# A change to a kernel

A Trainium2 kernel in Tile for eight cores. Each change is traced through the code before it is run; then its result is given, and at the end why.

## The inputs

From the reference program:

~~~python
D_MODEL = 1024
BATCH = 1
SEQ = 2048
DEPTH = 1
CTX_LEN = 256
GRID_W = 64
D_CONV = D_MODEL
CONV_K = 3
D_LSTM = D_MODEL
N_HEADS = 8
HEAD_DIM = D_LSTM // N_HEADS
CHUNK = 64
EPS = 1e-6
F_BIAS_LO = 3.0
F_BIAS_HI = 6.0
STATE_COLS = 3 * D_LSTM + 4 * N_HEADS
N_IN = STATE_COLS + 2 * D_LSTM + 4 * D_CONV + 2 * D_MODEL
kernel_name = "hybrid_conv_mlstm_prefix_block"
_drawn_inputs = setup_float32
def setup_float32(seed: int = 0) -> dict:
    key = jax.random.key(0)
    ks = jax.random.split(key, 17)
    nrm = lambda k, shape, s: jax.random.normal(k, shape, jnp.float32) * s
    b_in = nrm(ks[8], (DEPTH, N_IN), 0.02)
    f_bias = jnp.linspace(F_BIAS_LO, F_BIAS_HI, N_HEADS, dtype=jnp.float32)
    og = 3 * D_LSTM
    b_in = b_in.at[:, og + N_HEADS:og + 2 * N_HEADS].add(f_bias)
    b_in = b_in.at[:, og + 3 * N_HEADS:og + 4 * N_HEADS].add(f_bias)
    return {
        "x": nrm(ks[0], (BATCH, SEQ, D_MODEL), 1.0),
        "c": nrm(ks[1], (BATCH, D_MODEL), 1.0),
        "ctx": nrm(ks[2], (BATCH, CTX_LEN, D_MODEL), 1.0),
        "c_ctx": nrm(ks[3], (D_MODEL,), 1.0),
        "w_ada": nrm(ks[4], (DEPTH, D_MODEL, 3 * D_MODEL), 0.5 * D_MODEL ** -0.5),
        "b_ada": nrm(ks[5], (DEPTH, 3 * D_MODEL), 0.02),
        "g_norm": 1.0 + nrm(ks[6], (DEPTH, D_MODEL), 0.02),
        "w_in": nrm(ks[7], (DEPTH, D_MODEL, N_IN), D_MODEL ** -0.5),
        "b_in": b_in,
        "w_conv": nrm(ks[9], (DEPTH, CONV_K, D_CONV), CONV_K ** -0.5),
        "b_conv": nrm(ks[10], (DEPTH, D_CONV), 0.02),
        "g_head": 1.0 + nrm(ks[11], (DEPTH, D_LSTM), 0.02),
        "w_pa": nrm(ks[12], (DEPTH, D_CONV, D_MODEL), D_CONV ** -0.5),
        "w_pb": nrm(ks[13], (DEPTH, D_LSTM, D_MODEL), D_LSTM ** -0.5),
        "w_out": nrm(ks[14], (DEPTH, D_MODEL, D_MODEL), D_MODEL ** -0.5),
        "b_out": nrm(ks[15], (DEPTH, D_MODEL), 0.02),
        "g_final": 1.0 + nrm(ks[16], (D_MODEL,), 0.02),
    }
def setup_float32(seed=0):
    import zlib
    import numpy as np
    out = dict(_drawn_inputs(seed))
    spreads = {}
    factors = {'ctx': 55.024,
     'c_ctx': 63.592,
     'b_ada': 3.985,
     'g_norm': 8.0,
     'b_conv': 200.0,
     'g_head': 200.0,
     'b_out': 200.0,
     'g_final': 21.858,
     'w_pb': 5.897}
    for name, (base, spread) in spreads.items():
        noise = np.random.default_rng([zlib.crc32(name.encode()), seed]).standard_normal(out[name].shape)
        drawn = base * np.exp(spread * noise) if base else spread * noise
        out[name] = __import__('jax').numpy.asarray(drawn.astype(out[name].dtype))
    for name, factor in factors.items():
        out[name] = (out[name] * factor).astype(out[name].dtype)
    return out
def setup_inputs():
    return {k: jnp.asarray(v).astype(jnp.bfloat16) for k, v in setup_float32(0).items()}
~~~

## The kernel

This version passes the check below. Parts that the changes do not touch are left out, as marked.

~~~python
import concourse.bass as bass
from concourse import mybir
from concourse.libnrt import PhysicalAddress, get_dma_mask_from_physical, logical_to_physical_core_id
BF = mybir.dt.bfloat16
HF = mybir.dt.float16
F32 = mybir.dt.float32
ACT = mybir.ActivationFunctionType
ALU = mybir.AluOpType
RG = [list(range(8))]
SC = 128.0 ** -0.5
EPS = 1e-6
NEG = -1.0e30
def input_shard_spec():
    return {"w_ada": (None, None, ("core_a", "core_b", "hbm")), "ctx": (None, ("core_a", "core_b", "hbm"), None)}
def kernel(tc, ins, outs):
    nc = tc.nc
    out = outs[0]
    V, S, G, T, SP = nc.vector, nc.scalar, nc.gpsimd, nc.tensor, nc.sync
    def sync_dep(a, b):
        tc.add_manual_dep(
            a.ins,
            b.ins.name,
            mybir.DependencyInfo(mybir.DependencyClass.Sync, mybir.DependencyReason.DATA),
            reason="pace",
        )
    def after(a, b):
        tc.add_manual_dep(
            a.ins,
            b.ins.name,
            mybir.DependencyInfo(mybir.DependencyClass.NoSync, mybir.DependencyReason.DATA),
            reason="order",
        )
        return a
    def gather_at_rank0(dsts, srcs, stream):
        with tc.collective(replica_groups=RG, shared_outs=dsts, sems=len(dsts), stream=stream) as cc:
            for arm in tc.SwitchCoreId([mybir.EngineType.Pool], n=128):
                rank = arm.logical % 8
                ids = [logical_to_physical_core_id(arm.logical - rank + r) for r in range(8)]
                to = PhysicalAddress.from_phys(ids[0])
                for dst, src, sem in zip(dsts, srcs, cc.sems):
                    cc.remote_dma(
                        dst[:, rank, :], src, remote_sem=sem, pid=to.pnc, routing_id=to.rid,
                        dma_engine_mask=get_dma_mask_from_physical(ids[rank], ids[0]),
                    )
                if rank == 0:
                    inc = sum(bin(get_dma_mask_from_physical(ids[r], ids[0])).count("1") for r in range(8))
                    for dst, sem in zip(dsts, cc.sems):
                        cc.wait_inc(sem, inc, acquire=[dst])
    class Chain:
        def __init__(self, eng, names):
            self.eng, self.names, self.last, self.on = eng, names, None, False
        def __getattr__(self, n):
            f = getattr(self.eng, n)
            if n not in self.names:
                return f
            def call(*a, **k):
                i = f(*a, **k)
                if self.on:
                    if self.last is not None:
                        after(i, self.last)
                    self.last = i
                return i
            return call
    T = Chain(T, ("matmul", "transpose"))
    V = Chain(V, ("tensor_copy", "tensor_scalar", "tensor_tensor", "scalar_tensor_tensor"))
    S = Chain(S, ("activation", "copy"))
    def ordered(on):
        for e in (T, V, S):
            e.on, e.last = on, None
    def exchange(dst, src, stream, **pat):
        with tc.collective(replica_groups=RG, shared_outs=[dst], sems=1, stream=stream) as cc:
            (recv,) = cc.sems
            inc = cc.remote_dma_broadcast_einops(dst, src, remote_sem=recv, **pat)
            cc.wait_inc(recv, inc, acquire=[dst])
    import contextlib
    with contextlib.ExitStack() as st:
        P = st.enter_context(tc.sbuf_pool(name="P", bufs=1))
        HX = st.enter_context(tc.sbuf_pool(name="HX", bufs=1))
        R1 = st.enter_context(tc.sbuf_pool(name="R1", bufs=1))
        R3 = st.enter_context(tc.sbuf_pool(name="R3", bufs=1))
        R4 = st.enter_context(tc.sbuf_pool(name="R4", bufs=1))
        R5 = st.enter_context(tc.sbuf_pool(name="R5", bufs=1))
        R2 = st.enter_context(tc.sbuf_pool(name="R2", bufs=1))
        W = st.enter_context(tc.sbuf_pool(name="W", bufs=2))
        PS = st.enter_context(tc.psum_pool(name="PS", bufs=4))
        PT = st.enter_context(tc.psum_pool(name="PT", bufs=2))
        PO = st.enter_context(tc.psum_pool(name="PO", bufs=2))
        DR = st.enter_context(tc.tile_pool(name="DR", bufs=1, space=bass.MemoryType.DRAM))
        def mm_ps():
            return PS.tile([128, 512], F32, name="mm")
        K = 1024
        hx = [HX.tile([128, 8, 8, 128], HF, name=f"hx{r}", offset=16 * r * K) for r in range(2)]
        wad = R1.tile([128, 8, 384], BF, name="wad", offset=0)
        xgc = [R1.tile([128, 8, 128], HF, name=f"xgc{e}", offset=(8 + 2 * e) * K) for e in range(2)]
        hc = R1.tile([128, 8, 256], HF, name="hc", offset=24 * K)
        erow = P.tile([16, 128], BF, name="erow")
        erow2 = P.tile([32, 128], BF, name="erow2")
        xoc = R1.tile([32, 1024], BF, name="xoc", offset=18 * K)
        xo = P.tile([128, 2, 1024], BF, name="xo")
        junk1 = P.tile([1, 2], F32, name="junk1")
        V.memset(junk1[:], 0.0)
        S.activation(out=junk1[:, 1:2], in_=junk1[:, 0:1], func=ACT.Tanh)
        S.dma_start(out=erow[8:16, :], in_=ins["c_ctx"].rearrange("(r n) -> r n", n=128))
        S.dma_start(out=xoc[:], in_=ins["ctx"][0])
        SP.dma_start(out=erow[0:8, :], in_=ins["c"].rearrange("a (r n) -> (a r) n", n=128))
        wa = ins["w_ada"][0].rearrange("(k p) n -> p k n", p=128)
        SP.dma_start(out=wad[:, 0:4, :], in_=wa[:, 0:4, :])
        SP.dma_start(out=wad[:, 4:8, :], in_=wa[:, 4:8, :])
        SP.dma_start(out=erow2[0:24, :], in_=ins["b_ada"].rearrange("a (r n) -> (a r) n", n=128))
        SP.dma_start(out=erow2[24:32, :], in_=ins["g_norm"].rearrange("a (r n) -> (a r) n", n=128))
        pid_a = S.partition_id()
        for r in range(2):
            S.dma_start(out=xo[:, r, :], in_=ins["x"][0, bass.ds(pid_a * 128 + r * 1024, 128), :])
        pid = SP.partition_id()
        pid_v = V.partition_id()
        own = bass.ds(pid * 128, 128)
        wi = ins["w_in"][0].rearrange("(k p) n -> p k n", p=128)
        wkv = R3.tile([128, 8, 260], BF, name="wkv", offset=0)
        wg32 = P.tile([128, 8, 32], BF, name="wg32")
        SP.dma_start(out=wkv[:, 0:4, 0:128], in_=wi[:, 0:4, bass.ds(1024 + pid * 128, 128)])
        identf = P.tile([128, 128], F32, name="identf")
        G.memset(identf[:], 1.0)
        G.affine_select(out=identf[:], in_=identf[:], pattern=[[-1, 128]], compare_op=ALU.is_equal, fill=0.0, base=0, channel_multiplier=1)
        ident = P.tile([128, 128], BF, name="ident")
        G.tensor_copy(out=ident[:], in_=identf[:])
        identh = P.tile([128, 128], HF, name="identh")
        G.tensor_copy(out=identh[:], in_=identf[:])
        onesf = P.tile([128, 128], F32, name="onesf")
        G.memset(onesf[:], 1.0)
        onesb = P.tile([128, 128], BF, name="onesb")
        G.memset(onesb[:], 1.0)
        mhalf = P.tile([128, 8], F32, name="mhalf")
        G.memset(mhalf[:], -0.5)
        tri = []
        for d, sg in ((0, 1), (1, -1)):
            t_ = P.tile([128, 128], F32, name=f"tri{d}")
            G.affine_select(out=t_[:], in_=onesf[:], pattern=[[sg, 128]], compare_op=ALU.is_ge, fill=0.0, base=0, channel_multiplier=-sg)
            tri.append(t_)
        adag = P.tile([128, 8, 6], F32, name="adag")
        ss = P.tile([128, 4], F32, name="ss")
        rstd = P.tile([128, 4], F32, name="rstd")
        dgx = R3.tile([128, 3, 128], HF, name="dgx", offset=5 * K)
        junkA = R1.tile([128, 1024], BF, name="junkA", offset=28 * K)
        cc = tc.collective(replica_groups=RG, shared_outs=[adag[:]] + [t[:] for t in xgc] + [t[:] for t in hx], sems=7, stream="x")
        cc_ = cc.__enter__()
        def send(i, dst, src):
            inc = cc_.remote_dma_broadcast_einops(dst, src, remote_sem=cc_.sems[i], repeat="R p f -> S p R f")
            cc_.wait_inc(cc_.sems[i], inc, acquire=[dst])
        def square(col, np_, src):
            S.activation(out=junkA[0:np_, :], in_=src, func=ACT.Square, accum_out=ss[0:np_, col:col + 1])
        def var(col, np_):
            V.tensor_scalar(out=rstd[0:np_, col:col + 1], in0=ss[0:np_, col:col + 1], scalar1=1.0 / 1024, scalar2=EPS, op0=ALU.mult, op1=ALU.add)
        def power(col, np_):
            return G.tensor_tensor(out=rstd[0:np_, col:col + 1], in0=rstd[0:np_, col:col + 1], in1=mhalf[0:np_, 0:1], op=ALU.pow)
        def diag(col, np_):
            V.tensor_scalar(out=dgx[0:np_, col, 0:np_], in0=identf[0:np_, 0:np_], scalar1=rstd[0:np_, col:col + 1], scalar2=None, op0=ALU.mult)
        ordered(True)
        eps_ = PT.tile([128, 16], BF, name="sm")
        T.transpose(eps_[:], erow[:], ident[0:16, 0:16])
        th = P.tile([128, 16], F32, name="th")
        S.activation(out=th[:], in_=eps_[:], func=ACT.Tanh, scale=0.5)
        square(2, 32, xoc[:])
        ccol = P.tile([128, 16], F32, name="ccol")
        V.tensor_copy(out=ccol[:], in_=eps_[:])
        scf = P.tile([128, 16], F32, name="scf")
        scv = P.tile([128, 4, 8], BF, name="scv")
        s2 = lambda i: scv[:, i:i + 2, :].rearrange("p a b -> p (a b)")
        V.scalar_tensor_tensor(out=s2(0), in0=th[:], scalar=1.0, in1=ccol[:], op0=ALU.add, op1=ALU.mult)
        V.scalar_tensor_tensor(out=scf[:], in0=th[:], scalar=1.0, in1=ccol[:], op0=ALU.add, op1=ALU.mult)
        V.tensor_tensor(out=s2(2), in0=scf[:], in1=s2(0), op=ALU.subtract)
        var(2, 32)
        power(2, 32)
        diag(2, 32)
        aps = PT.tile([128, 3, 4], F32, name="sm")
        for k in range(8):
            for j in range(3):
                T.matmul(aps[:, j, :], lhsT=wad[:, k, j * 128:(j + 1) * 128], rhs=scv[:, :, k], start=(k == 0 and j == 0), stop=(k == 7 and j == 2))
        adt = P.tile([128, 3, 4], F32, name="adt")
        V.tensor_scalar(out=adt[:], in0=aps[:], scalar1=0.5, scalar2=None, op0=ALU.mult)
        adao = P.tile([128, 6], F32, name="adao")
        adao_i = V.tensor_tensor(out=adao[:].rearrange("p (a b) -> p a b", b=2), in0=adt[:, :, 0:2], in1=adt[:, :, 2:4], op=ALU.add)
        send(0, adag[:], adao[:])
        sync_dep(SP.dma_start(out=wkv[:, 4:8, 0:128], in_=wi[:, 4:8, bass.ds(1024 + pid * 128, 128)]), adao_i)
        sync_dep(SP.dma_start(out=wkv[:, :, 128:256], in_=wi[:, :, bass.ds(2048 + pid * 128, 128)]), adao_i)
        sync_dep(SP.dma_start(out=wg32[:], in_=wi[:, :, 3072:3104]), adao_i)
        bkv = P.tile([128, 256], BF, name="bkv")
        SP.dma_start(out=bkv[:, 0:128], in_=ins["b_in"][0:1, bass.ds(1024 + pid * 128, 128)].broadcast_to([128, 128]))
        SP.dma_start(out=bkv[:, 128:256], in_=ins["b_in"][0:1, bass.ds(2048 + pid * 128, 128)].broadcast_to([128, 128]))
        bg32 = P.tile([128, 32], BF, name="bg32")
        SP.dma_start(out=bg32[:], in_=ins["b_in"][0:1, 3072:3104].broadcast_to([128, 32]))
        brow = P.tile([30, 128], BF, name="brow")
        SP.dma_start(out=brow[0:3, :], in_=ins["b_in"][0, 0:3072].rearrange("(r n) -> r n", n=1024)[:, own])
        SP.dma_start(out=brow[3:9, :], in_=ins["b_in"][0, 3104:3104 + 6144].rearrange("(r n) -> r n", n=1024)[:, own])
        SP.dma_start(out=brow[9:12, :], in_=ins["w_conv"][0][:, own])
        SP.dma_start(out=brow[12:13, :], in_=ins["b_conv"][:, own])
        SP.dma_start(out=brow[13:14, :], in_=ins["g_head"][:, own])
        SP.dma_start(out=brow[14:30, :], in_=ins["b_in"][0, 9248:11296].rearrange("(r n) -> r n", n=128))
        square(0, 128, xo[:, 0, :])
        cps = [PO.tile([128, 2, 130], F32, name="o") for _ in range(2)]
        for k in range(8):
            T.matmul(cps[k // 4][:, 0, (k % 4) * 32:(k % 4 + 1) * 32], lhsT=xoc[:, k * 128:(k + 1) * 128], rhs=dgx[0:32, 2, 0:32], start=True, stop=True)
        bgp = PT.tile([128, 32], BF, name="sm")
        T.transpose(bgp[:], erow2[:], ident[0:32, 0:32])
        ecol = P.tile([128, 32], F32, name="ecol")
        S.copy(out=ecol[:], in_=bgp[:])
        square(1, 128, xo[:, 1, :])
        var(0, 128)
        after(power(0, 128), cc_.last_trigger)
        diag(0, 128)
        xps = {}
        def diag_x(r):
            for e in range(2):
                xps[r, e] = mm_ps()
                for k in range(4):
                    T.matmul(xps[r, e][:, k * 128:(k + 1) * 128], lhsT=xo[:, r, (4 * e + k) * 128:(4 * e + k + 1) * 128], rhs=dgx[:, r, :], start=True, stop=True)
        diag_x(0)
        adab = P.tile([128, 24, 2], F32, name="adab")
        V.tensor_tensor(
            out=adab[:], in0=adag[:].rearrange("p r (j c) -> p (r j) c", c=2),
            in1=ecol[:, 0:24].unsqueeze(2).broadcast_to([128, 24, 2]), op=ALU.add)
        gsc = P.tile([128, 8, 2], F32, name="gsc")
        V.scalar_tensor_tensor(out=gsc[:], in0=adab[:, 8:16, :], scalar=1.0, in1=ecol[:, 24:32].unsqueeze(2).broadcast_to([128, 8, 2]), op0=ALU.add, op1=ALU.mult)
        var(1, 128)
        power(1, 128)
        def modulate(dst, src, k, c, on_act):
            if on_act:
                S.activation(out=dst, in_=src, func=ACT.Identity, scale=gsc[:, k, c:c + 1], bias=adab[:, k, c:c + 1])
            else:
                V.tensor_scalar(out=dst, in0=src, scalar1=gsc[:, k, c:c + 1], scalar2=adab[:, k, c:c + 1], op0=ALU.mult, op1=ALU.add)
        for e in range(2):
            xsc = R1.tile([128, 128], HF, name=f"xsc{e}", offset=16 * K + 512 * e)
            xsf = R1.tile([128, 128], F32, name=f"xsf{e}", offset=17 * K + 512 * e)
            x3 = lambda ap: ap.rearrange("p (k t) -> p k t", t=32)
            col4 = lambda t: t.unsqueeze(2).broadcast_to([128, 4, 32])
            V.tensor_tensor(out=x3(xsf[:]), in0=x3(cps[e][:, 0, 0:128]), in1=col4(gsc[:, 4 * e:4 * e + 4, 1]), op=ALU.mult)
            V.tensor_tensor(out=x3(xsc[:]), in0=x3(xsf[:]), in1=col4(adab[:, 4 * e:4 * e + 4, 1]), op=ALU.add)
            send(1 + e, xgc[e][:], xsc[:])
        diag(1, 128)
        diag_x(1)
        xs = [[R1.tile([128, 4, 128], HF, name=f"xs{r}{e}", offset=(20 + 2 * r + e) * K) for e in range(2)] for r in range(2)]
        def send_x(r, e):
            for k in range(4):
                modulate(xs[r][e][:, k, :], xps[r, e][:, k * 128:(k + 1) * 128], 4 * e + k, 0, 1 - e)
            send(3 + 2 * r + e, hx[r][:, :, 4 * e:4 * e + 4, :].rearrange("p r k t -> p r (k t)"), xs[r][e][:].rearrange("p k t -> p (k t)"))
        def ctx_layout(e):
            V.tensor_copy(out=hc[:, 4 * e:4 * e + 4, :].rearrange("p k (r t) -> p k r t", t=32), in_=xgc[e][:].rearrange("p r (k t) -> p k r t", t=32))
        send_x(0, 0)
        send_x(0, 1)
        V.tensor_copy(out=wkv[:, :, 256:260], in_=wg32[:].rearrange("p k (g h) -> p k g h", h=8)[:, :, :, bass.ds(pid_v, 1)].rearrange("p k g h -> p k (g h)"))
        ctx_layout(0)
        ctx_layout(1)
        send_x(1, 0)
        send_x(1, 1)
        cc.__exit__(None, None, None)
        mod_last = V.last
        bps = PT.tile([128, 30], BF, name="sm")
        T.transpose(bps[:], brow[:], ident[0:30, 0:30])
        bcol = P.tile([128, 30], F32, name="bcol")
        V.tensor_copy(out=bcol[:], in_=bps[:])
        hcol = P.tile([128, 30], F32, name="hcol")
        V.tensor_scalar(out=hcol[:], in0=bcol[:], scalar1=0.5, scalar2=None, op0=ALU.mult)
        bqs = P.tile([128, 1], F32, name="bqs")
        V.tensor_scalar(out=bqs[:], in0=bcol[:, 0:1], scalar1=SC, scalar2=None, op0=ALU.mult)
        gh4 = P.tile([128, 1], F32, name="gh4")
        V.tensor_scalar(out=gh4[:], in0=bcol[:, 13:14], scalar1=0.25, scalar2=None, op0=ALU.mult)
        gb4 = P.tile([128, 4], F32, name="gb4")
        V.tensor_copy(out=gb4[:], in_=bg32[:].rearrange("p (g h) -> p g h", h=8)[:, :, bass.ds(pid_v, 1)].rearrange("p g h -> p (g h)"))
        ordered(False)
        kvt = P.tile([128, 18, 2, 130], HF, name="kvt")
        G.memset(kvt[:, :, 1, 128:129], 1.0)
        gt = P.tile([128, 4, 20], F32, name="gt")
        kT = R5.tile([128, 2048], HF, name="kT", offset=0)
        qT = [None] * 4
        def col(d, c):
            if c < 2:
                return c if d == 0 else 16 + c
            return c if d == 0 else c - 2
        scaled = {}
        def hb(b, k):
            return hx[b // 2][:, 4 * (b % 2):4 * (b % 2) + 4, k, :]
        def kv_evac(ps, c):
            V.tensor_tensor(out=kvt[:, c, :, 0:128], in0=ps[:, 0:256].rearrange("p (a b) -> p a b", a=2), in1=bkv[:].rearrange("p (a b) -> p a b", a=2), op=ALU.add)
            for sl in (c, c + 18) if c < 2 else (c,):
                V.tensor_tensor(out=gt[:, :, sl], in0=ps[:, 256:260], in1=gb4[:], op=ALU.add)
        def kv_tile(c):
            o = PO.tile([128, 2, 130], F32, name="o")
            ps = o[:].rearrange("p a b -> p (a b)")
            for k in range(8):
                T.matmul(ps, lhsT=hc[:, k, c * 128:(c + 1) * 128], rhs=wkv[:, k, :], start=(k == 0), stop=(k == 7))
            kv_evac(ps, c)
        last_kv = {}
        def kv_group(p, ps):
            for e in range(2):
                for j in range(len(ps)):
                    c = p + j
                    for k in range(4 * e, 4 * e + 4):
                        last_kv[p] = T.matmul(ps[j], lhsT=hx[c // 8][:, c % 8, k, :], rhs=wkv[:, k, :], start=(k == 0), stop=(k == 7))
            for j in range(len(ps)):
                kv_evac(ps[j], 2 + p + j)
        def k_transpose(p):
            kps = PT.tile([128, 4, 128], HF, name="sm")
            for j in range(4):
                T.transpose(kps[:, j, :], kvt[:, 2 + 4 * p + j, 0, 0:128], identh[:])
            S.copy(out=kT[:, p * 512:(p + 1) * 512], in_=kps[:].rearrange("p a b -> p (a b)"))
        for c in range(2):
            kv_tile(c)
        ps6 = [mm_ps()[:, 0:260] for _ in range(4)] + [PT.tile([128, 512], F32, name="sm")[:, 0:260] for _ in range(2)]
        kv_group(0, ps6)
        w7 = R2.tile([128, 7, 8, 128], BF, name="w7", offset=0)
        offs = [0, 3104, 4128, 5152, 6176, 7200, 8224]
        for g in (0, 2, 1, 4, 5, 3, 6):
            i_ = SP.dma_start(out=w7[:, g], in_=wi[:, :, bass.ds(offs[g] + pid * 128, 128)])
            sync_dep(i_, last_kv[0])
        hxo = R4.tile([128, 8, 256], HF, name="hxo", offset=0)
        for r in range(2):
# ... lines 316 to 318 left out
        def load_mb(q):
            MBs[q] = W.tile([128, 2, 4, 128], F32, name="MB")
            for d in range(2):
                n0 = 4 * q + (2 if d == 0 else 0)
                MBs[q, "i"] = SP.dma_start(out=MBs[q][:, d].rearrange("p a b -> p (a b)"), in_=md[d:d + 1, n0:n0 + 4, :].rearrange("a n t -> a (n t)").broadcast_to([128, 512]))
        f2 = lambda t: t[:].rearrange("p a b -> p (a b)")
        lf = P.tile([128, 2, 20], F32, name="lf")
        la = P.tile([128, 2, 20], F32, name="la")
        lq = P.tile([128, 2, 18], F32, name="lq")
        bs = P.tile([128, 4, 18], F32, name="bs")
        vv = P.tile([128, 2, 18], F32, name="vv")
        vrow = R3.tile([18, 2, 128], F32, name="vrow", offset=5 * K)
        cmx = R3.tile([18, 2, 128], F32, name="cmx", offset=6 * K)
        dg = P.tile([18, 2, 18], F32, name="dg")
        vx = P.tile([128, 2, 18], F32, name="vx")
        mc = P.tile([128, 2, 19], F32, name="mc")
        mp = P.tile([128, 2, 18], F32, name="mp")
        me = P.tile([128, 2, 18], F32, name="me")
        ex = P.tile([128, 2, 36], F32, name="ex")
        nM = R3.tile([18, 2, 128], F32, name="nM", offset=7 * K)
        md = DR.tile([2, 18, 128], F32, name="md")
        fl = P.tile([128, 2, 16], F32, name="fl")
        def gate_chain():
            gf = gt[:].rearrange("p (d g) n -> p d g n", g=2)[:, :, 1, :]
            V.tensor_scalar(out=la[:], in0=gf, scalar1=-1.0, scalar2=None, op0=ALU.mult)
            V.tensor_tensor(out=la[:], in0=la[:], in1=gf, op=ALU.max)
            S.activation(out=f2(la), in_=f2(la), func=ACT.Exp, scale=-1.0)
            S.activation(out=f2(la), in_=f2(la), func=ACT.Ln, bias=1.0)
            V.tensor_scalar(out=lf[:], in0=gf, scalar1=0.0, scalar2=None, op0=ALU.min)
            V.tensor_tensor(out=f2(lf), in0=f2(lf), in1=f2(la), op=ALU.subtract)
            for d in range(2):
                V.tensor_copy(out=lq[:, d, :], in_=lf[:, d, 2 * d:2 * d + 18])
            yield
            bp = PT.tile([128, 4, 18], F32, name="sm")
# ... lines 353 to 359 left out
            vps = PT.tile([18, 2, 128], F32, name="sm")
# ... lines 361 to 364 left out
            V.tensor_tensor_scan(out=cmx[:, 1, ::-1], data0=vrow[:, 1, ::-1], data1=vrow[:, 1, ::-1], initial=-3.0e38, op0=ALU.max, op1=ALU.max)
            V.tensor_scalar(out=dg[:, 0, :], in0=identf[0:18, 0:18], scalar1=cmx[:, 0, 127:128], scalar2=None, op0=ALU.mult)
            V.tensor_scalar(out=dg[:, 1, :], in0=identf[0:18, 0:18], scalar1=cmx[:, 1, 0:1], scalar2=None, op0=ALU.mult)
            yield
            vxp = PT.tile([128, 2, 18], F32, name="sm")
# ... lines 370 to 382 left out
            mps = PT.tile([18, 2, 128], F32, name="sm")
            for d in range(2):
                T.transpose(mps[:, d, :], mp[:, d, :], identf[:])
            V.tensor_tensor(out=f2(nM), in0=f2(mps), in1=f2(cmx), op=ALU.max)
            V.tensor_scalar(out=f2(nM), in0=f2(nM), scalar1=-1.0, scalar2=None, op0=ALU.mult)
            for d in range(2):
                SP.dma_start(out=md[d], in_=nM[:, d, :])
            yield
            nmt = PT.tile([128, 2, 18], F32, name="sm")
# ... lines 392 to 398 left out
        gfb = P.tile([128, 1024], BF, name="gfb")
        bob = P.tile([128, 1024], BF, name="bob")
        wg = R1.tile([128, 8, 2048], BF, name="wg", offset=0)
        def late_loads():
            for k in range(8):
                i_ = SP.dma_start(out=wg[:, k, :], in_=wi[:, k, 9248:11296])
                sync_dep(i_, MBs[1, "i"])
            sync_dep(SP.dma_start(out=gfb[:], in_=ins["g_final"][0:1024].unsqueeze(0).broadcast_to([128, 1024])), MBs[1, "i"])
            sync_dep(SP.dma_start(out=bob[:], in_=ins["b_out"][0:1, :].broadcast_to([128, 1024])), MBs[1, "i"])
        cst = {}
        for d in range(2):
            order = list(range(0, 17)) if d == 0 else [1, 0] + list(range(17, 2, -1))
            cst[d] = order
        cur = [None, None]
        vws = [None, None]
        Cb = P.tile([128, 2, 2, 16, 130], BF, name="Cb")
        def put_state(d, c, src):
            G.tensor_copy(out=Cb[:, 0, d, c, 0:129], in_=src[:, 0:129])
            G.tensor_tensor(out=Cb[:, 1, d, c, 0:129], in0=src[:, 0:129], in1=Cb[:, 0, d, c, 0:129], op=ALU.subtract)
        def state_steps():
          for step in range(17):
            yield
            for d in range(2):
# ... lines 422 to 425 left out
                if step % 4 == 0:
                    vws[d] = W.tile([128, 4, 130], BF, name=f"vw{d}")
                    for i in range(min(4, 17 - step)):
                        c_ = cst[d][step + i]
                        n_ = d * 18 + col(d, c_)
                        V.tensor_scalar(out=vws[d][:, i, 0:129], in0=kvt[:, c_, 1, 0:129], scalar1=ex[:, 1, n_:n_ + 1], scalar2=None, op0=ALU.mult)
                sp_ = PO.tile([128, 2, 130], F32, name="o")
                T.matmul(sp_[:, 0, 0:129], lhsT=kvt[:, c, 0, 0:128], rhs=vws[d][:, step % 4, 0:129], start=True, stop=True)
                cn = W.tile([128, 130], F32, name=f"C{d}")
# ... lines 435 to 440 left out
          put_state(1, 0, cur[1])
        Gb = [None] * 4
        ysend = [P.tile([128, 8, 2, 128], BF, name="ys0"), R4.tile([128, 8, 2, 128], BF, name="ys1", offset=0)]
        yr = [P.tile([128, 8, 256], BF, name="yr0"), R5.tile([128, 8, 256], BF, name="yr1", offset=0)]
        r64 = lambda ap: ap.rearrange("p (r t) -> p r t", t=64)
        r128 = lambda ap: ap.rearrange("p (r t) -> p r t", t=128)
        def proj(g, b):
            ps = mm_ps()
            for k in range(8):
                T.matmul(ps[:], lhsT=w7[:, g, k, :], rhs=hb(b, k), start=(k == 0), stop=(k == 7))
            return ps
        def bk(b):
            return slice(b * 512, (b + 1) * 512)
        def proj_q(b):
            yield
            ps = proj(0, b)
            qT[b] = W.tile([128, 512], HF, name="qT", bufs=4)
            S.activation(out=qT[b][:], in_=ps[:], func=ACT.Identity, scale=SC, bias=bqs[:])
        def proj_gate(b):
            yield
            pz = proj(2, b)
            tz = W.tile([128, 512], BF, name="t5", bufs=9)
            S.activation(out=tz[:], in_=pz[:], func=ACT.Tanh, scale=0.5, bias=hcol[:, 4:5])
            zb = W.tile([128, 512], BF, name="t5", bufs=9)
            S.activation(out=zb[:], in_=pz[:], func=ACT.Identity, bias=bcol[:, 4:5])
            za = W.tile([128, 512], BF, name="t5", bufs=9)
            V.scalar_tensor_tensor(out=za[:], in0=tz[:], scalar=1.0, in1=zb[:], op0=ALU.add, op1=ALU.mult)
            yield
            po = proj(1, b)
            to = W.tile([128, 512], BF, name="t5", bufs=9)
            S.activation(out=to[:], in_=po[:], func=ACT.Tanh, scale=0.5, bias=hcol[:, 3:4])
            Gb[b] = W.tile([128, 512], BF, name="Gb", bufs=3)
            V.scalar_tensor_tensor(out=Gb[b][:], in0=to[:], scalar=1.0, in1=za[:], op0=ALU.add, op1=ALU.mult)
        def conv_branch(b):
            yield
            pc = proj(4, b)
            ca = W.tile([128, 512], BF, name="t5", bufs=9)
            S.activation(out=ca[:], in_=pc[:], func=ACT.Identity, bias=bcol[:, 6:7])
            yield
            px = proj(5, b)
            u = W.tile([128, 512], BF, name="t5", bufs=9)
            V.scalar_tensor_tensor(out=u[:], in0=px[:], scalar=bcol[:, 7:8], in1=ca[:], op0=ALU.add, op1=ALU.mult)
            cv = W.tile([128, 512], F32, name="cv", bufs=1)
            V.tensor_scalar(out=cv[:], in0=u[:], scalar1=bcol[:, 10:11], scalar2=bcol[:, 12:13], op0=ALU.mult, op1=ALU.add)
            u3, c3 = r64(u[:]), r64(cv[:])
            V.scalar_tensor_tensor(out=c3[:, :, 1:64], in0=u3[:, :, 0:63], scalar=bcol[:, 9:10], in1=c3[:, :, 1:64], op0=ALU.mult, op1=ALU.add)
            V.scalar_tensor_tensor(out=c3[:, :, 0:63], in0=u3[:, :, 1:64], scalar=bcol[:, 11:12], in1=c3[:, :, 0:63], op0=ALU.mult, op1=ALU.add)
            yield
            pb = proj(3, b)
            m1 = W.tile([128, 512], BF, name="m1")
            V.scalar_tensor_tensor(out=m1[:], in0=pb[:], scalar=bcol[:, 5:6], in1=cv[:], op0=ALU.add, op1=ALU.mult)
            yield
            pz = proj(6, b)
            tz = W.tile([128, 512], BF, name="t5", bufs=9)
            S.activation(out=tz[:], in_=pz[:], func=ACT.Tanh, scale=0.5, bias=hcol[:, 8:9])
            zb = W.tile([128, 512], BF, name="t5", bufs=9)
            S.activation(out=zb[:], in_=pz[:], func=ACT.Identity, scale=0.5, bias=hcol[:, 8:9])
            za = W.tile([128, 512], BF, name="t5", bufs=9)
            V.scalar_tensor_tensor(out=za[:], in0=tz[:], scalar=1.0, in1=zb[:], op0=ALU.add, op1=ALU.mult)
            V.tensor_tensor(out=ysend[b // 2][:, 4 * (b % 2):4 * (b % 2) + 4, 0, :], in0=r128(m1[:]), in1=r128(za[:]), op=ALU.mult)
        def lstm(q):
            if q not in MBs:
                load_mb(q)
            MB = MBs[q]
            D = W.tile([128, 2, 4, 128], BF, name="D")
            Wq = W.tile([128, 2, 4, 128], HF, name="Wq")
# ... lines 507 to 515 left out
            sps = PT.tile([128, 512], F32, name="sm")
# ... lines 517 to 522 left out
            h = W.tile([128, 4, 128], BF, name="h")
            hs = W.tile([128, 4], F32, name="hs")
            for j in range(4):
# ... lines 526 to 528 left out
                op_ = PO.tile([128, 2, 130], F32, name="o")
# ... lines 530 to 533 left out
                den = W.tile([128, 2, 1], F32, name="den")
# ... lines 535 to 537 left out
                t1 = W.tile([128, 128], F32, name="t1")
# ... lines 539 to 544 left out
            hps = PT.tile([128, 4, 128], BF, name="sm")
            for j in range(4):
                S.mul(h[:, j, :], h[:, j, :], hs[:, j:j + 1])
                T.transpose(hps[:, j, :], h[:, j, :], ident[:])
            V.scalar_tensor_tensor(out=ysend[q // 2][:, 4 * (q % 2):4 * (q % 2) + 4, 1, :], in0=hps[:], scalar=gh4[:], in1=r128(Gb[q][:]), op0=ALU.mult, op1=ALU.mult)
        tg = R3.tile([128, 16, 256], BF, name="tg", offset=0)
        def gates():
            for m in range(0, 16, 2):
                yield
                ps = mm_ps()
                for e in range(2):
                    for k in range(8):
                        T.matmul(ps[:, e * 256:(e + 1) * 256], lhsT=wg[:, k, (m + e) * 128:(m + e + 1) * 128], rhs=hxo[:, k, :], start=(k == 0), stop=(k == 7))
                for e in range(2):
                    S.activation(out=tg[:, m + e, :], in_=ps[:, e * 256:(e + 1) * 256], func=ACT.Tanh, scale=0.5, bias=hcol[:, 14 + m + e:15 + m + e])
        gtb = P.tile([128, 1024], BF, name="gtb")
        def gate_rows():
            for e in range(2):
                gp = mm_ps()
                for k in range(4 * e, 4 * e + 4):
                    gd = W.tile([128, 128], BF, name="gd")
                    V.tensor_scalar(out=gd[:], in0=ident[:], scalar1=adab[:, 16 + k, 0:1], scalar2=None, op0=ALU.mult)
                    T.matmul(gp[:, (k % 4) * 128:(k % 4 + 1) * 128], lhsT=onesb[:], rhs=gd[:], start=True, stop=True)
                S.mul(gtb[:, e * 512:(e + 1) * 512], gp[:], 0.5)
        def residual():
            V.scalar_tensor_tensor(out=bob[:], in0=bob[:], scalar=2.0, in1=gtb[:], op0=ALU.mult, op1=ALU.mult)
            for r in range(2):
                V.tensor_tensor(out=xo[:, r, :], in0=xo[:, r, :], in1=bob[:], op=ALU.add)
        def load_rows(t, nm):
            src = ins[nm][0].rearrange("(k p) n -> p k n", p=128)
            for k in range(0, 8, 2):
                sync_dep(SP.dma_start(out=t[:, k:k + 2, :], in_=src[:, k:k + 2, :]), MBs[1, "i"])
        def run(main, side, n=1):
            main, side = iter(main), iter(side)
            for _ in main:
                for _ in range(n):
                    next(side, None)
            for _ in side:
                pass
        def seq(*gs):
            for g in gs:
                yield from g
# ... lines 587 to 599 left out
        wpb = R1.tile([128, 8, 1024], BF, name="wpb", offset=32 * K)
        wo = HX.tile([128, 8, 1024], BF, name="wo", offset=0)
# ... lines 602 to 605 left out
        G_ = gates()
        run(lstm(1), (next(G_, None) for _ in range(4)))
        exchange(yr[0][:], ysend[0][:].rearrange("p s a t -> p s (a t)"), "y", rearrange="R p S f -> S p R f")
        for k in range(8):
            V.tensor_tensor(out=wo[:, k, :], in0=wo[:, k, :], in1=gtb[:], op=ALU.mult)
        run(lstm(2), G_)
        wpa = R1.tile([128, 8, 1024], BF, name="wpa", offset=16 * K)
# ... lines 613 to 617 left out
        o_all = [R1.tile([128, 8, 1024], BF, name="oall0", offset=0), HX.tile([128, 8, 1024], BF, name="oall1", offset=16 * K)]
        for r in range(2):
            mg = R2.tile([128, 8, 128], BF, name="mg", offset=12 * K)
            for mh in range(2):
                prods = []
                for ab, wt in ((0, wpa), (1, wpb)):
                    ps = mm_ps()
                    for m in range(4):
                        mm = mh * 4 + m
                        for k in range(8):
                            T.matmul(ps[:, m * 128:(m + 1) * 128], lhsT=wt[:, k, mm * 128:(mm + 1) * 128], rhs=yr[r][:, k, ab * 128:(ab + 1) * 128], start=(k == 0), stop=(k == 7))
                    pr = W.tile([128, 512], BF, name="t5", bufs=9)
                    V.scalar_tensor_tensor(out=pr[:].rearrange("p (a b) -> p a b", a=4), in0=tg[:, ab * 8 + mh * 4:ab * 8 + mh * 4 + 4, r * 128:(r + 1) * 128], scalar=1.0,
# ... lines 631 to 633 left out
            y = R2.tile([128, 1024], F32, name=f"y{r}", offset=4 * r * K)
            fs = W.tile([128, 4], F32, name="fs")
            cuts = [(0, 512), (512, 1024)] if r == 0 else [(0, 512), (512, 768), (768, 1024)]
            for i, (a, b) in enumerate(cuts):
# ... lines 638 to 644 left out
                jk = W.tile([128, 512], BF, name="t5", bufs=9)
# ... lines 646 to 661 left out
            fo = [R2.tile([128, w], BF, name=f"fo{r}{i}", offset=(8 + 2 * r) * K + 2 * w * i) for i in range(n)]
# ... lines 663 to 672 left out
~~~

## The check

Each version is built for the chip and then run in the instruction-level simulator with its race detector on. The run must end, and the outputs must be finite and agree with the reference within bounds. A version can fail by a data race, a semaphore race, a deadlock, NaN or inf, wrong values, a read of memory that it has not written, or a refusal by the build. The simulator fills memory that was never written with NaN and refuses most reads of bytes that still belong to an earlier tile. Tile gives a tile its slot at its first write; tiles of one tag take their slots in the order in which the code first writes them, while other ready work may be reordered; a deadlock over slots is found when the kernel is built.

## Change 1, to the kernel above

~~~diff
--- before.py
+++ after.py
@@ -92,7 +92,6 @@
         hx = [HX.tile([128, 8, 8, 128], HF, name=f"hx{r}", offset=16 * r * K) for r in range(2)]
         wad = R1.tile([128, 8, 384], BF, name="wad", offset=0)
         xgc = [R1.tile([128, 8, 128], HF, name=f"xgc{e}", offset=(8 + 2 * e) * K) for e in range(2)]
-        hc = R1.tile([128, 8, 256], HF, name="hc", offset=24 * K)
         erow = P.tile([16, 128], BF, name="erow")
         erow2 = P.tile([32, 128], BF, name="erow2")
         xoc = R1.tile([32, 1024], BF, name="xoc", offset=18 * K)
@@ -100,12 +99,12 @@
         junk1 = P.tile([1, 2], F32, name="junk1")
         V.memset(junk1[:], 0.0)
         S.activation(out=junk1[:, 1:2], in_=junk1[:, 0:1], func=ACT.Tanh)
+        wa = ins["w_ada"][0].rearrange("(k p) n -> p k n", p=128)
+        S.dma_start(out=erow[0:8, :], in_=ins["c"].rearrange("a (r n) -> (a r) n", n=128))
+        SP.dma_start(out=wad[:, 0:4, :], in_=wa[:, 0:4, :])
         S.dma_start(out=erow[8:16, :], in_=ins["c_ctx"].rearrange("(r n) -> r n", n=128))
+        SP.dma_start(out=wad[:, 4:8, :], in_=wa[:, 4:8, :])
         S.dma_start(out=xoc[:], in_=ins["ctx"][0])
-        SP.dma_start(out=erow[0:8, :], in_=ins["c"].rearrange("a (r n) -> (a r) n", n=128))
-        wa = ins["w_ada"][0].rearrange("(k p) n -> p k n", p=128)
-        SP.dma_start(out=wad[:, 0:4, :], in_=wa[:, 0:4, :])
-        SP.dma_start(out=wad[:, 4:8, :], in_=wa[:, 4:8, :])
         SP.dma_start(out=erow2[0:24, :], in_=ins["b_ada"].rearrange("a (r n) -> (a r) n", n=128))
         SP.dma_start(out=erow2[24:32, :], in_=ins["g_norm"].rearrange("a (r n) -> (a r) n", n=128))
         pid_a = S.partition_id()
@@ -117,7 +116,6 @@
         wi = ins["w_in"][0].rearrange("(k p) n -> p k n", p=128)
         wkv = R3.tile([128, 8, 260], BF, name="wkv", offset=0)
         wg32 = P.tile([128, 8, 32], BF, name="wg32")
-        SP.dma_start(out=wkv[:, 0:4, 0:128], in_=wi[:, 0:4, bass.ds(1024 + pid * 128, 128)])
         identf = P.tile([128, 128], F32, name="identf")
         G.memset(identf[:], 1.0)
         G.affine_select(out=identf[:], in_=identf[:], pattern=[[-1, 128]], compare_op=ALU.is_equal, fill=0.0, base=0, channel_multiplier=1)
@@ -170,31 +168,17 @@
         V.tensor_tensor(out=s2(2), in0=scf[:], in1=s2(0), op=ALU.subtract)
         var(2, 32)
         power(2, 32)
-        diag(2, 32)
         aps = PT.tile([128, 3, 4], F32, name="sm")
         for k in range(8):
             for j in range(3):
                 T.matmul(aps[:, j, :], lhsT=wad[:, k, j * 128:(j + 1) * 128], rhs=scv[:, :, k], start=(k == 0 and j == 0), stop=(k == 7 and j == 2))
         adt = P.tile([128, 3, 4], F32, name="adt")
-        V.tensor_scalar(out=adt[:], in0=aps[:], scalar1=0.5, scalar2=None, op0=ALU.mult)
+        adt_i = V.tensor_scalar(out=adt[:], in0=aps[:], scalar1=0.5, scalar2=None, op0=ALU.mult)
         adao = P.tile([128, 6], F32, name="adao")
         adao_i = V.tensor_tensor(out=adao[:].rearrange("p (a b) -> p a b", b=2), in0=adt[:, :, 0:2], in1=adt[:, :, 2:4], op=ALU.add)
         send(0, adag[:], adao[:])
-        sync_dep(SP.dma_start(out=wkv[:, 4:8, 0:128], in_=wi[:, 4:8, bass.ds(1024 + pid * 128, 128)]), adao_i)
-        sync_dep(SP.dma_start(out=wkv[:, :, 128:256], in_=wi[:, :, bass.ds(2048 + pid * 128, 128)]), adao_i)
-        sync_dep(SP.dma_start(out=wg32[:], in_=wi[:, :, 3072:3104]), adao_i)
-        bkv = P.tile([128, 256], BF, name="bkv")
-        SP.dma_start(out=bkv[:, 0:128], in_=ins["b_in"][0:1, bass.ds(1024 + pid * 128, 128)].broadcast_to([128, 128]))
-        SP.dma_start(out=bkv[:, 128:256], in_=ins["b_in"][0:1, bass.ds(2048 + pid * 128, 128)].broadcast_to([128, 128]))
-        bg32 = P.tile([128, 32], BF, name="bg32")
-        SP.dma_start(out=bg32[:], in_=ins["b_in"][0:1, 3072:3104].broadcast_to([128, 32]))
-        brow = P.tile([30, 128], BF, name="brow")
-        SP.dma_start(out=brow[0:3, :], in_=ins["b_in"][0, 0:3072].rearrange("(r n) -> r n", n=1024)[:, own])
-        SP.dma_start(out=brow[3:9, :], in_=ins["b_in"][0, 3104:3104 + 6144].rearrange("(r n) -> r n", n=1024)[:, own])
-        SP.dma_start(out=brow[9:12, :], in_=ins["w_conv"][0][:, own])
-        SP.dma_start(out=brow[12:13, :], in_=ins["b_conv"][:, own])
-        SP.dma_start(out=brow[13:14, :], in_=ins["g_head"][:, own])
-        SP.dma_start(out=brow[14:30, :], in_=ins["b_in"][0, 9248:11296].rearrange("(r n) -> r n", n=128))
+        sync_dep(SP.dma_start(out=wkv[:, :, 0:128], in_=wi[:, :, bass.ds(1024 + pid * 128, 128)]), adt_i)
+        diag(2, 32)
         square(0, 128, xo[:, 0, :])
         cps = [PO.tile([128, 2, 130], F32, name="o") for _ in range(2)]
         for k in range(8):
@@ -233,8 +217,25 @@
             x3 = lambda ap: ap.rearrange("p (k t) -> p k t", t=32)
             col4 = lambda t: t.unsqueeze(2).broadcast_to([128, 4, 32])
             V.tensor_tensor(out=x3(xsf[:]), in0=x3(cps[e][:, 0, 0:128]), in1=col4(gsc[:, 4 * e:4 * e + 4, 1]), op=ALU.mult)
-            V.tensor_tensor(out=x3(xsc[:]), in0=x3(xsf[:]), in1=col4(adab[:, 4 * e:4 * e + 4, 1]), op=ALU.add)
+            xsc_i = V.tensor_tensor(out=x3(xsc[:]), in0=x3(xsf[:]), in1=col4(adab[:, 4 * e:4 * e + 4, 1]), op=ALU.add)
             send(1 + e, xgc[e][:], xsc[:])
+        sync_dep(SP.dma_start(out=wkv[:, :, 128:256], in_=wi[:, :, bass.ds(2048 + pid * 128, 128)]), xsc_i)
+        SP.dma_start(out=wg32[:], in_=wi[:, :, 3072:3104])
+        bkv = P.tile([128, 256], BF, name="bkv")
+        SP.dma_start(out=bkv[:, 0:128], in_=ins["b_in"][0:1, bass.ds(1024 + pid * 128, 128)].broadcast_to([128, 128]))
+        SP.dma_start(out=bkv[:, 128:256], in_=ins["b_in"][0:1, bass.ds(2048 + pid * 128, 128)].broadcast_to([128, 128]))
+        bg32 = P.tile([128, 32], BF, name="bg32")
+        SP.dma_start(out=bg32[:], in_=ins["b_in"][0:1, 3072:3104].broadcast_to([128, 32]))
+        brow = P.tile([30, 128], BF, name="brow")
+        for d_, s_ in (
+            (brow[0:3, :], ins["b_in"][0, 0:3072].rearrange("(r n) -> r n", n=1024)[:, own]),
+            (brow[3:9, :], ins["b_in"][0, 3104:3104 + 6144].rearrange("(r n) -> r n", n=1024)[:, own]),
+            (brow[9:12, :], ins["w_conv"][0][:, own]),
+            (brow[12:13, :], ins["b_conv"][:, own]),
+            (brow[13:14, :], ins["g_head"][:, own]),
+            (brow[14:30, :], ins["b_in"][0, 9248:11296].rearrange("(r n) -> r n", n=128)),
+        ):
+            sync_dep(SP.dma_start(out=d_, in_=s_), xsc_i)
         diag(1, 128)
         diag_x(1)
         xs = [[R1.tile([128, 4, 128], HF, name=f"xs{r}{e}", offset=(20 + 2 * r + e) * K) for e in range(2)] for r in range(2)]
@@ -242,29 +243,14 @@
             for k in range(4):
                 modulate(xs[r][e][:, k, :], xps[r, e][:, k * 128:(k + 1) * 128], 4 * e + k, 0, 1 - e)
             send(3 + 2 * r + e, hx[r][:, :, 4 * e:4 * e + 4, :].rearrange("p r k t -> p r (k t)"), xs[r][e][:].rearrange("p k t -> p (k t)"))
-        def ctx_layout(e):
-            V.tensor_copy(out=hc[:, 4 * e:4 * e + 4, :].rearrange("p k (r t) -> p k r t", t=32), in_=xgc[e][:].rearrange("p r (k t) -> p k r t", t=32))
         send_x(0, 0)
         send_x(0, 1)
-        V.tensor_copy(out=wkv[:, :, 256:260], in_=wg32[:].rearrange("p k (g h) -> p k g h", h=8)[:, :, :, bass.ds(pid_v, 1)].rearrange("p k g h -> p k (g h)"))
-        ctx_layout(0)
-        ctx_layout(1)
         send_x(1, 0)
         send_x(1, 1)
-        cc.__exit__(None, None, None)
-        mod_last = V.last
-        bps = PT.tile([128, 30], BF, name="sm")
-        T.transpose(bps[:], brow[:], ident[0:30, 0:30])
-        bcol = P.tile([128, 30], F32, name="bcol")
-        V.tensor_copy(out=bcol[:], in_=bps[:])
-        hcol = P.tile([128, 30], F32, name="hcol")
-        V.tensor_scalar(out=hcol[:], in0=bcol[:], scalar1=0.5, scalar2=None, op0=ALU.mult)
-        bqs = P.tile([128, 1], F32, name="bqs")
-        V.tensor_scalar(out=bqs[:], in0=bcol[:, 0:1], scalar1=SC, scalar2=None, op0=ALU.mult)
-        gh4 = P.tile([128, 1], F32, name="gh4")
-        V.tensor_scalar(out=gh4[:], in0=bcol[:, 13:14], scalar1=0.25, scalar2=None, op0=ALU.mult)
+        V.tensor_copy(out=wkv[:, :, 256:260], in_=wg32[:].rearrange("p k (g h) -> p k g h", h=8)[:, :, :, bass.ds(pid_v, 1)].rearrange("p k g h -> p k (g h)"))
         gb4 = P.tile([128, 4], F32, name="gb4")
         V.tensor_copy(out=gb4[:], in_=bg32[:].rearrange("p (g h) -> p g h", h=8)[:, :, bass.ds(pid_v, 1)].rearrange("p g h -> p (g h)"))
+        cc.__exit__(None, None, None)
         ordered(False)
         kvt = P.tile([128, 18, 2, 130], HF, name="kvt")
         G.memset(kvt[:, :, 1, 128:129], 1.0)
@@ -282,12 +268,6 @@
             V.tensor_tensor(out=kvt[:, c, :, 0:128], in0=ps[:, 0:256].rearrange("p (a b) -> p a b", a=2), in1=bkv[:].rearrange("p (a b) -> p a b", a=2), op=ALU.add)
             for sl in (c, c + 18) if c < 2 else (c,):
                 V.tensor_tensor(out=gt[:, :, sl], in0=ps[:, 256:260], in1=gb4[:], op=ALU.add)
-        def kv_tile(c):
-            o = PO.tile([128, 2, 130], F32, name="o")
-            ps = o[:].rearrange("p a b -> p (a b)")
-            for k in range(8):
-                T.matmul(ps, lhsT=hc[:, k, c * 128:(c + 1) * 128], rhs=wkv[:, k, :], start=(k == 0), stop=(k == 7))
-            kv_evac(ps, c)
         last_kv = {}
         def kv_group(p, ps):
             for e in range(2):
@@ -302,10 +282,26 @@
             for j in range(4):
                 T.transpose(kps[:, j, :], kvt[:, 2 + 4 * p + j, 0, 0:128], identh[:])
             S.copy(out=kT[:, p * 512:(p + 1) * 512], in_=kps[:].rearrange("p a b -> p (a b)"))
+        ops = [PO.tile([128, 2, 130], F32, name="o")[:].rearrange("p a b -> p (a b)") for c in range(2)]
+        for a, b in ((0, 128), (128, 260)):
+            for e in range(2):
+                for c in range(2):
+                    for k in range(4):
+                        T.matmul(ops[c][:, a:b], lhsT=xgc[e][:, 4 * c:4 * c + 4, k * 32:(k + 1) * 32], rhs=wkv[:, 4 * e + k, a:b], start=(e == 0 and k == 0), stop=(e == 1 and k == 3))
         for c in range(2):
-            kv_tile(c)
+            kv_evac(ops[c], c)
         ps6 = [mm_ps()[:, 0:260] for _ in range(4)] + [PT.tile([128, 512], F32, name="sm")[:, 0:260] for _ in range(2)]
         kv_group(0, ps6)
+        bps = PT.tile([128, 30], BF, name="sm")
+        T.transpose(bps[:], brow[:], ident[0:30, 0:30])
+        bcol = P.tile([128, 30], F32, name="bcol")
+        V.tensor_copy(out=bcol[:], in_=bps[:])
+        hcol = P.tile([128, 30], F32, name="hcol")
+        V.tensor_scalar(out=hcol[:], in0=bcol[:], scalar1=0.5, scalar2=None, op0=ALU.mult)
+        bqs = P.tile([128, 1], F32, name="bqs")
+        V.tensor_scalar(out=bqs[:], in0=bcol[:, 0:1], scalar1=SC, scalar2=None, op0=ALU.mult)
+        gh4 = P.tile([128, 1], F32, name="gh4")
+        V.tensor_scalar(out=gh4[:], in0=bcol[:, 13:14], scalar1=0.25, scalar2=None, op0=ALU.mult)
         w7 = R2.tile([128, 7, 8, 128], BF, name="w7", offset=0)
         offs = [0, 3104, 4128, 5152, 6176, 7200, 8224]
         for g in (0, 2, 1, 4, 5, 3, 6):
~~~

### Trace

1. The diff in its order.
   - `hc` (R1, 24K) goes.
   - The `c` rows of `erow` move to the S queue, and the `wad` halves interleave with the S loads.
   - The early `wkv[:, 0:4, 0:128]` load goes.
   - `diag(2, 32)` moves behind `send(0, ...)`. One load of `wkv[:, :, 0:128]` now depends on `adt_i`.
   - The `wkv[:, :, 128:256]`, `wg32`, `bkv`, `bg32` and `brow` loads move behind the context sends, some of them tied to `xsc_i`.
   - `ctx_layout` goes. The gate column copy and `gb4` move to just before `cc.__exit__`, and `mod_last` goes.
   - `kv_tile` goes. Two PO tiles (tag "o") are filled directly from `xgc` in two column ranges.
   - `bps`, `bcol`, `hcol`, `bqs` and `gh4` move behind `kv_group(0, ps6)`, with `bps` in PT tag "sm".

2. Start loads. `wa` is now defined before its first use. `erow[0:8]` and `erow[8:16]` are both on S, `wad[:, 0:4]` and `wad[:, 4:8]` are both on SP, and `xoc` is on S. Every row that `T.transpose(eps_[:], erow[:], ...)` reads (16) is still written under its name. The transpose depends on both loads as data, so the change of queue alters only timing.

3. `wkv` coverage. Its row is 260 columns. Columns 0:128 come from the `adt_i` load for all eight k, 128:256 from the `xsc_i` load, and 256:260 from the V copy out of `wg32`. That makes 128 + 128 + 4 = 260. Nothing reads `wkv` before the new matmuls. `wg32` is loaded before the copy in code, and Tile carries that dependency. At 8*260*2 = 4160 bytes the tile stays below `dgx` at 5K.

4. Can the SP waits close a cycle? `sync_dep(a, b)` makes the DMA depend on the V instruction. `adt_i` needs `aps`, hence `wad` and `erow`, both issued earlier. `xsc_i` for e=1 needs `cps`, `gsc` and `adab`. Those need `adag`, whose arrival rests on each core's `adao`, and `ecol`, from the `erow2` loads ahead on SP. None of them needs `wkv`, `brow`, `wg32` or `bkv`. Even with the SP queue held at `xsc_i`, V can reach it. No cycle forms.

5. `diag(2, 32)` after `adao` in the V chain. The chain is now `var(2)`, `adt`, `adao`, `diag(2)`, `var(0)`. The T chain is `aps`, then `cps`, which needs `dgx[0:32, 2, 0:32]`. `adt` waits on `aps`, which does not need `dgx`. `power(2, 32)` on G still precedes `diag(2)` through `rstd`. The order is acyclic.

6. V chain at the end. After `send_x(1, 1)` come the `wkv[:, :, 256:260]` copy and `gb4`. Both wait for SP loads that stand well before them in the code. The sends wait on neither copy, so peers are not held. Both loads complete locally, so `cc.__exit__` coming later adds no wait among cores.

7. Who writes `xgc` before the new reads? `send(1 + e, xgc[e][:], xsc[:])` ends in `cc_.wait_inc(..., acquire=[dst])`. The readers now stand after `cc.__exit__`, as those of `hx` do, and follow the acquire as reads of that tile. Each `xgc` is 8*128*2 = 2048 bytes, at 8K and 10K. `wad` ends at 6K, `xsc0` begins at 16K and `xs` covers 20K to 24K. The next tile over these bytes is `wg` (R1 offset 0), 8*2048*2 = 32K. Its write waits for the release, which depends on all accessors, the matmuls included.

8. Layout. `ctx_layout` sent `xgc[e][p, r, k*32+t]` to `hc[p, 4e+k, r*32+t]`. The old lhsT was `hc[:, k, c*128:(c+1)*128]`, so tokens r = 4c..4c+3. The new lhsT is `xgc[e][:, 4*c:4*c+4, k*32:(k+1)*32]`.
   - First trip e=0, c=0, k=0: r 0..3, elements 0..31, against `wkv[:, 0, ...]`.
   - Middle trip e=0, c=1, k=3: r 4..7, elements 96..127, against `wkv[:, 3, ...]`.
   - Last trip e=1, c=1, k=3: against `wkv[:, 7, ...]`.

   Each has 4*32 = 128 columns in token order. The sum over the feature blocks keeps the order 0..7, and the dtypes HF and BF are those of the old product.

9. Is the lhsT legal? Dim 0 is the partition, and the later dims step 128 and 1 elements inside the row. That is the partition form the Trainium skill's SBUF page requires. The stationary operand has 128 columns, and the matmul output is 128 or 132 fp32 columns in PSUM, at most 1040 bytes into one bank.

10. Accumulation flags. Does the second range's `start=True` clear an open sum? For `ops[0]` the first range issues 4 matmuls at e=0, then `ops[1]` has its 4 in another bank, then 4 at e=1 with stop at k=3. Only then does the range 128:260 start. The Trainium skill's PSUM page says the flag clears the bits of the whole bank and no data, so columns 0:128 keep their finished sums. The second group's first matmul overwrites its disjoint columns, and the later ones add.

11. `ordered(False)` precedes these matmuls. Could a range 128:260 start be hoisted while e=1 of the first range waits for `xgc[1]`? Tile gives two TensorE instructions on the same bank queue order, and the TensorE page says matmuls start and complete in program order. That closes the hoist, since each tile is one bank. `kv_evac` reads both ranges, so it follows all 16 matmuls of its tile.

12. Slots. PO has 2: `cps` twice, released by the `xsf` reads, then `ops` twice, both live together. `kv_evac` frees both before the next "o" tile. PT has 2: `eps_`, `aps`, `bgp`, then two for `ps6[4:6]`, then `bps`. `bps` waits for the evacuation of `ps6[4]`, a V instruction that does not need `bcol`. `kv_evac` uses only `bkv` and `gb4`. The banks stay at 4 + 2 + 2 = 8.

13. Moved names. `brow` gets 3 + 6 + 3 + 1 + 1 + 16 = 30 rows, and the transpose reads 30. No printed line reads `bcol`, `hcol`, `bqs` or `gh4` between the old place and the new. `gh4` still reads column 13, `g_head`, and `bqs` column 0. `hc`, `ctx_layout` and `kv_tile` have no printed reader left. `mod_last` has none printed either; omitted lines such as 316 to 318 cannot be inspected, and no guess is made.

14. Weighing. The riskiest new access is the pair of column groups in one PO bank, fed directly from the remotely written `xgc`. The `acquire=[dst]` of `wait_inc`, the finished first range and the same-bank queue order close it. The residual doubt is a hidden use of `mod_last` or a builder check on the split lhsT. The forecast is that the version passes.

Verdict before the run: it passes the check (chance of passing: 87 in 100).

### Result

The version was refused by the build.

~~~text
AssertionError: matmul: the stationary operand (lhsT) lowers to [[1024, 128], [128, 4], [1, 32]], which must be a [K, M] pattern with exactly one free dimension (got 3 dims including the partition dim); slice or rearrange lhsT so its free dims merge (the compiler back end: "RHS AP can only have one free dimension")
~~~

## Trying a fix

The message names a stationary operand `[[1024, 128], [128, 4], [1, 32]]`, and M may have only one free dimension. That is the change's `lhsT=xgc[e][:, 4 * c:4 * c + 4, k * 32:(k + 1) * 32]`: 1024 elements is the partition row, 128 the step between ranks, 1 the step between tokens. Rank and token merge only if the rank step is 32 token steps, and 128 is not 32 * 1. Step 9 checked the partition dimension but not this. The removed `hc` was contiguous. A repair must give one constant step while still feeding from `xgc`. If the sender stores feature block k innermost in `xsc`, an element lies at r*128 + t*4 + k = 4*(r*32 + t) + k, so step 4 covers 128 tokens. No other printed lhsT has two unmergeable free dimensions, and staging through `hc` would undo the change.

~~~diff
--- before.py
+++ after.py
@@ -218,5 +218,5 @@
             col4 = lambda t: t.unsqueeze(2).broadcast_to([128, 4, 32])
             V.tensor_tensor(out=x3(xsf[:]), in0=x3(cps[e][:, 0, 0:128]), in1=col4(gsc[:, 4 * e:4 * e + 4, 1]), op=ALU.mult)
-            xsc_i = V.tensor_tensor(out=x3(xsc[:]), in0=x3(xsf[:]), in1=col4(adab[:, 4 * e:4 * e + 4, 1]), op=ALU.add)
+            xsc_i = V.tensor_tensor(out=xsc[:].rearrange("p (t k) -> p k t", k=4), in0=x3(xsf[:]), in1=col4(adab[:, 4 * e:4 * e + 4, 1]), op=ALU.add)
             send(1 + e, xgc[e][:], xsc[:])
         sync_dep(SP.dma_start(out=wkv[:, :, 128:256], in_=wi[:, :, bass.ds(2048 + pid * 128, 128)]), xsc_i)
@@ -288,5 +288,5 @@
                 for c in range(2):
                     for k in range(4):
-                        T.matmul(ops[c][:, a:b], lhsT=xgc[e][:, 4 * c:4 * c + 4, k * 32:(k + 1) * 32], rhs=wkv[:, 4 * e + k, a:b], start=(e == 0 and k == 0), stop=(e == 1 and k == 3))
+                        T.matmul(ops[c][:, a:b], lhsT=xgc[e][:].rearrange("p r f -> p (r f)").rearrange("p (n k) -> p k n", k=4)[:, k, c * 128:(c + 1) * 128], rhs=wkv[:, 4 * e + k, a:b], start=(e == 0 and k == 0), stop=(e == 1 and k == 3))
         for c in range(2):
             kv_evac(ops[c], c)
~~~

The lhsT becomes `[[1024, 128], [4, 128]]`, one free dimension. Its last element is 4*255 + 3 = 1023, inside the row, and tokens stay in order. The send still moves 128 contiguous elements per partition, and `xsf` keeps its layout. New risks are the stepped write of `xsc` and the step of 4 in the stationary read. Behind this fault a left-out reader of the removed `mod_last` could still show. Both weigh little against passing. Chance of passing: 84 in 100.

The patched version passed the check.

The run confirms the stationary operand with step 4 and gives right values in the simulator; the patched version was not run on a chip. The patch cures the fault for the check. It gives up the adjacent elements of the `xsc` write and of the stationary read, and no part of the change. "staging through `hc` would undo the change" is too strong: it would take back the direct feed, not the moved loads or the column ranges.

## Why change 1 failed

The build's own message gives the deciding rule: the stationary operand is a [K, M] pattern with exactly one free dimension. The first new context matmul, with e=0, c=0, k=0, already breaks it. Before the change, `ctx_layout` protected these lines: its two `V.tensor_copy` calls put the tokens of each feature block side by side in `hc`, and `lhsT` was read from there.

On a chip. The build refuses this version, so no program exists and nothing reaches a chip.

The trace in hindsight. Step 9 went wrong. It said "Dim 0 is the partition, and the later dims step 128 and 1 elements inside the row. That is the partition form the Trainium skill's SBUF page requires." It had the right steps, but tested them only against the partition rule and did not ask whether they merge. Step 8 had just shown what `ctx_layout` reordered, and every other printed `lhsT` has a single free dim, for example `hx[c // 8][:, c % 8, k, :]`. A vector copy that existed only to feed `hc[:, k, c*128:(c+1)*128]` was a strong hint. Step 14 did name "a builder check on the split lhsT" as a doubt but left the chance at 87.

The patched version keeps the accumulation of step 10 in two ranges and the moved loads. Its run gave right values, so its schedule kept the ranges from harming each other. The build also completed without `mod_last`, which settles the other doubt of step 14.

To carry over. When a change feeds a matmul's lhsT straight from a tile in another layout, write out its [step, count] pairs and check that the free dims merge into one (outer step equal to inner step times inner count). The right number of columns is not enough.
